# Rotary embedding in the attention block: partner-half exchange moved to DMA, with the key, query and prompt-split steps rescheduled around it

A Trainium2 kernel in Tile, reviewed for correctness before it was run.

## The reference

~~~python
import jax, jax.numpy as jnp
from jax import lax
import numpy as np
D_MODEL = 1024
BATCH = 1
SEQ = 128
DEPTH = 2
DEC_BATCH = 1
DEC_SEQ = 512
PAST_LEN = 128
GRID_W = 64
N_MOD = 9
D_FF = 2816
N_CM_LAYERS = (DEPTH + 1) // 2
N_ATTN_LAYERS = DEPTH // 2
CONV_CH = D_MODEL // 2
CONV_WIDTH = 31
SGU_CH = D_MODEL // 2
SGU_GROUPS = 4
CHUNK = 128
SGU_GC = SGU_CH // SGU_GROUPS
HEAD_DIM = 64
N_HEADS = D_MODEL // HEAD_DIM
N_KV_HEADS = 4
GROUP = N_HEADS // N_KV_HEADS
Q_DIM = N_HEADS * HEAD_DIM
KV_DIM = N_KV_HEADS * HEAD_DIM
BLOCK = 128
WINDOW = 128
ROPE_HALF = HEAD_DIM // 2
ROPE_BASE = 10000.0
EPS = 1e-6
NEG_INF = -1e30
ATTN_SCALE = HEAD_DIM ** -0.5
kernel_name = "hybrid_dit_conv_gmlp_swa_step"
def rms_norm(x, g):
    xf = x.astype(jnp.float32)
    y = xf * lax.rsqrt(jnp.mean(xf * xf, axis=-1, keepdims=True) + EPS)
    return (y * g.astype(jnp.float32)).astype(x.dtype)
def layer_norm(x, g, b):
    xf = x.astype(jnp.float32)
    mu = jnp.mean(xf, axis=-1, keepdims=True)
    var = jnp.mean(jnp.square(xf - mu), axis=-1, keepdims=True)
    y = (xf - mu) * lax.rsqrt(var + EPS)
    return (y * g.astype(jnp.float32) + b.astype(jnp.float32)).astype(x.dtype)
def modulation(cond, w_mod, b_mod):
    m = jax.nn.silu(cond) @ w_mod + b_mod
    return m.reshape(cond.shape[0], N_MOD, D_MODEL)
def pre(x, m, g, slot):
    h = rms_norm(x, g)
    return h * (1 + m[:, 3 * slot + 1][:, None, :]) + m[:, 3 * slot][:, None, :]
def residual(x, y, m, g, slot, weight):
    return x + weight * m[:, 3 * slot + 2][:, None, :] * rms_norm(y, g)
def swiglu(h, wg, wu, wd):
    return (jax.nn.silu(h @ wg) * (h @ wu)) @ wd
def conv_gmlp(h, w_in, conv_w, conv_b, cln_g, cln_b, sln_g, sln_b, sgu_w, sgu_b, w_out):
    B, T, _ = h.shape
    z = h @ w_in
    a_val, a_gate, u, v = jnp.split(z, [CONV_CH, 2 * CONV_CH, 2 * CONV_CH + SGU_CH], axis=-1)
    g = a_val * jax.nn.sigmoid(a_gate)
    g = lax.conv_general_dilated(
        g, conv_w[:, None, :], window_strides=(1,),
        padding=[(CONV_WIDTH // 2, CONV_WIDTH // 2)],
        dimension_numbers=('NWC', 'WIO', 'NWC'),
        feature_group_count=CONV_CH) + conv_b
    a_out = jax.nn.silu(layer_norm(g, cln_g, cln_b))
    u = jax.nn.gelu(u)
    v = layer_norm(jax.nn.gelu(v), sln_g, sln_b)
    vc = v.reshape(B, T // CHUNK, CHUNK, SGU_GROUPS, SGU_GC)
    vc = jnp.einsum('gpq,bnqgc->bnpgc', sgu_w, vc) + sgu_b.T[:, :, None]
    b_out = u * vc.reshape(B, T, SGU_CH)
    return jnp.concatenate([a_out, b_out], axis=-1) @ w_out
def split_qkv(z):
    B, T, _ = z.shape
    q = z[..., :Q_DIM].reshape(B, T, N_KV_HEADS, GROUP, HEAD_DIM)
    k = z[..., Q_DIM:Q_DIM + KV_DIM].reshape(B, T, N_KV_HEADS, HEAD_DIM)
    v = z[..., Q_DIM + KV_DIM:].reshape(B, T, N_KV_HEADS, HEAD_DIM)
    return q, k, v
def axial_angles(T):
    rows = T // GRID_W
    r = jnp.repeat(jnp.arange(rows), GRID_W).astype(jnp.float32)
    col = jnp.tile(jnp.arange(GRID_W), rows).astype(jnp.float32)
    inv_freq = jnp.power(ROPE_BASE, -jnp.arange(0, ROPE_HALF, 2, dtype=jnp.float32) / ROPE_HALF)
    return r[:, None] * inv_freq[None, :], col[:, None] * inv_freq[None, :]
def rope_half(xp, ang):
    T, F = ang.shape
    shp = (1, T) + (1,) * (xp.ndim - 3) + (F,)
    cos = jnp.cos(ang).reshape(shp).astype(xp.dtype)
    sin = jnp.sin(ang).reshape(shp).astype(xp.dtype)
    a, b = xp[..., :F], xp[..., F:]
    return jnp.concatenate([a * cos - b * sin, b * cos + a * sin], axis=-1)
def axial_rope(x, ang_r, ang_c):
    return jnp.concatenate([rope_half(x[..., :ROPE_HALF], ang_r),
                            rope_half(x[..., ROPE_HALF:], ang_c)], axis=-1)
def sink_softmax(s, sink):
    col = jnp.broadcast_to(sink.astype(jnp.float32).reshape(1, N_KV_HEADS, GROUP, 1, 1),
                           s.shape[:-1] + (1,))
    p = jax.nn.softmax(jnp.concatenate([s, col], axis=-1), axis=-1)
    return p[..., :-1]
def context_attention(q, k, v, sink):
    B, L = q.shape[:2]
    def one_block(i):
        qb = lax.dynamic_slice_in_dim(q, i * BLOCK, BLOCK, axis=1)
        s = jnp.einsum('bqkgd,bskd->bkgqs', qb, k).astype(jnp.float32) * ATTN_SCALE
        p = sink_softmax(s, sink).astype(v.dtype)
        return jnp.einsum('bkgqs,bskd->bqkgd', p, v)
    o = lax.map(one_block, jnp.arange(L // BLOCK))
    return jnp.moveaxis(o, 0, 1).reshape(B, L, Q_DIM)
def latent_attention(q, k, v, k_ctx, v_ctx, sink):
    B, T = q.shape[:2]
    pad = ((0, 0), (BLOCK, BLOCK), (0, 0), (0, 0))
    kpad = jnp.pad(k, pad)
    vpad = jnp.pad(v, pad)
    def one_block(i):
        start = i * BLOCK
        qb = lax.dynamic_slice_in_dim(q, start, BLOCK, axis=1)
        kb = lax.dynamic_slice_in_dim(kpad, start, 3 * BLOCK, axis=1)
        vb = lax.dynamic_slice_in_dim(vpad, start, 3 * BLOCK, axis=1)
        qpos = start + jnp.arange(BLOCK)
        kpos = start - BLOCK + jnp.arange(3 * BLOCK)
        valid = ((jnp.abs(qpos[:, None] - kpos[None, :]) <= WINDOW)
                 & (kpos[None, :] >= 0) & (kpos[None, :] < T))
        s_loc = jnp.einsum('bqkgd,bskd->bkgqs', qb, kb).astype(jnp.float32) * ATTN_SCALE
        s_loc = jnp.where(valid, s_loc, NEG_INF)
        s_ctx = jnp.einsum('bqkgd,bskd->bkgqs', qb, k_ctx).astype(jnp.float32) * ATTN_SCALE
        p = sink_softmax(jnp.concatenate([s_loc, s_ctx], axis=-1), sink).astype(v.dtype)
        return (jnp.einsum('bkgqs,bskd->bqkgd', p[..., :3 * BLOCK], vb)
                + jnp.einsum('bkgqs,bskd->bqkgd', p[..., 3 * BLOCK:], v_ctx))
    o = lax.map(one_block, jnp.arange(T // BLOCK))
    return jnp.moveaxis(o, 0, 1).reshape(B, T, Q_DIM)
def setup_inputs(seed: int = 0) -> dict:
    key = jax.random.key(seed)
    ks = iter(jax.random.split(key, 32))
    f32 = jnp.float32
    def nrm(shape, scale=1.0):
        return jax.random.normal(next(ks), shape, f32) * scale
    return {
        "x_prompt": nrm((BATCH, SEQ, D_MODEL)),
        "x_sample": nrm((DEC_BATCH, DEC_SEQ, D_MODEL)),
        "cache_k": nrm((DEC_BATCH, N_ATTN_LAYERS, PAST_LEN, N_KV_HEADS, HEAD_DIM)),
        "cache_v": nrm((DEC_BATCH, N_ATTN_LAYERS, PAST_LEN, N_KV_HEADS, HEAD_DIM)),
        "c": nrm((DEC_BATCH, D_MODEL)),
        "c_ctx": nrm((D_MODEL,)),
        "w_mod": nrm((DEPTH, D_MODEL, N_MOD * D_MODEL), D_MODEL ** -0.5),
        "b_mod": nrm((DEPTH, N_MOD * D_MODEL), 0.02),
        "norm_w": 1.0 + nrm((DEPTH, 6, D_MODEL), 0.02),
        "ffn_w_gate": nrm((DEPTH, 2, D_MODEL, D_FF), D_MODEL ** -0.5),
        "ffn_w_up": nrm((DEPTH, 2, D_MODEL, D_FF), D_MODEL ** -0.5),
        "ffn_w_down": nrm((DEPTH, 2, D_FF, D_MODEL), D_FF ** -0.5),
        "cm_w_in": nrm((N_CM_LAYERS, D_MODEL, 2 * CONV_CH + 2 * SGU_CH), D_MODEL ** -0.5),
        "cm_conv_w": nrm((N_CM_LAYERS, CONV_WIDTH, CONV_CH), CONV_WIDTH ** -0.5),
        "cm_conv_b": nrm((N_CM_LAYERS, CONV_CH), 0.02),
        "cm_conv_ln_g": 1.0 + nrm((N_CM_LAYERS, CONV_CH), 0.02),
        "cm_conv_ln_b": nrm((N_CM_LAYERS, CONV_CH), 0.02),
        "cm_sgu_ln_g": 1.0 + nrm((N_CM_LAYERS, SGU_CH), 0.02),
        "cm_sgu_ln_b": nrm((N_CM_LAYERS, SGU_CH), 0.02),
        "cm_sgu_w": nrm((N_CM_LAYERS, SGU_GROUPS, CHUNK, CHUNK), CHUNK ** -0.5),
        "cm_sgu_b": nrm((N_CM_LAYERS, SGU_GROUPS, CHUNK), 0.02),
        "cm_w_out": nrm((N_CM_LAYERS, CONV_CH + SGU_CH, D_MODEL), (CONV_CH + SGU_CH) ** -0.5),
        "attn_w_qkv": nrm((N_ATTN_LAYERS, D_MODEL, Q_DIM + 2 * KV_DIM), D_MODEL ** -0.5),
        "attn_w_o": nrm((N_ATTN_LAYERS, Q_DIM, D_MODEL), Q_DIM ** -0.5),
        "attn_sink": nrm((N_ATTN_LAYERS, N_HEADS), 0.5),
    }
def reference(x_prompt, x_sample, cache_k, cache_v, c, c_ctx, w_mod, b_mod, norm_w,
              ffn_w_gate, ffn_w_up, ffn_w_down, cm_w_in, cm_conv_w, cm_conv_b,
              cm_conv_ln_g, cm_conv_ln_b, cm_sgu_ln_g, cm_sgu_ln_b, cm_sgu_w, cm_sgu_b,
              cm_w_out, attn_w_qkv, attn_w_o, attn_sink):
    xp, xs = x_prompt, x_sample
    ang_r, ang_c = axial_angles(xs.shape[1])
    new_k, new_v = [], []
    for l in range(DEPTH):
        mp = modulation(c_ctx[None, :], w_mod[l], b_mod[l])
        ms = modulation(c, w_mod[l], b_mod[l])
        f1 = (ffn_w_gate[l, 0], ffn_w_up[l, 0], ffn_w_down[l, 0])
        xp = residual(xp, swiglu(pre(xp, mp, norm_w[l, 0], 0), *f1), mp, norm_w[l, 1], 0, 0.5)
        xs = residual(xs, swiglu(pre(xs, ms, norm_w[l, 0], 0), *f1), ms, norm_w[l, 1], 0, 0.5)
        hp = pre(xp, mp, norm_w[l, 2], 1)
        hs = pre(xs, ms, norm_w[l, 2], 1)
        j = l // 2
        if l % 2 == 0:
            cm = (cm_w_in[j], cm_conv_w[j], cm_conv_b[j], cm_conv_ln_g[j], cm_conv_ln_b[j],
                  cm_sgu_ln_g[j], cm_sgu_ln_b[j], cm_sgu_w[j], cm_sgu_b[j], cm_w_out[j])
            yp = conv_gmlp(hp, *cm)
            ys = conv_gmlp(hs, *cm)
        else:
            qp, kp, vp = split_qkv(hp @ attn_w_qkv[j])
            yp = context_attention(qp, kp, vp, attn_sink[j].reshape(N_KV_HEADS, GROUP)) @ attn_w_o[j]
            new_k.append(kp)
            new_v.append(vp)
            qs, ks_, vs = split_qkv(hs @ attn_w_qkv[j])
            qs = axial_rope(qs, ang_r, ang_c)
            ks_ = axial_rope(ks_, ang_r, ang_c)
            ys = latent_attention(qs, ks_, vs, cache_k[:, j], cache_v[:, j],
                                  attn_sink[j].reshape(N_KV_HEADS, GROUP)) @ attn_w_o[j]
        xp = residual(xp, yp, mp, norm_w[l, 3], 1, 1.0)
        xs = residual(xs, ys, ms, norm_w[l, 3], 1, 1.0)
        f2 = (ffn_w_gate[l, 1], ffn_w_up[l, 1], ffn_w_down[l, 1])
        xp = residual(xp, swiglu(pre(xp, mp, norm_w[l, 4], 2), *f2), mp, norm_w[l, 5], 2, 0.5)
        xs = residual(xs, swiglu(pre(xs, ms, norm_w[l, 4], 2), *f2), ms, norm_w[l, 5], 2, 0.5)
    return (xp, xs, jnp.stack(new_k, axis=1), jnp.stack(new_v, axis=1))
_first_inputs = setup_inputs
def setup_inputs(seed=0):
    import zlib
    import numpy as np
    out = dict(_first_inputs(seed))
    spreads = {}
    factors = {'cm_conv_b': 5.696,
     'cm_conv_ln_g': 6.669,
     'cm_conv_ln_b': 7.423,
     'cm_sgu_ln_g': 7.002,
     'cm_sgu_ln_b': 6.939,
     'cm_sgu_b': 6.693,
     'attn_sink': 8.0}
    for name, (base, spread) in spreads.items():
        noise = np.random.default_rng([zlib.crc32(name.encode()), seed]).standard_normal(out[name].shape)
        drawn = base * np.exp(spread * noise) if base else spread * noise
        out[name] = __import__('jax').numpy.asarray(drawn.astype(out[name].dtype))
    for name, factor in factors.items():
        out[name] = (out[name] * factor).astype(out[name].dtype)
    return out
_narrow_inputs = setup_inputs
def setup_inputs(seed=0):
    out = dict(_narrow_inputs(seed))
    wider = {'cm_conv_ln_g': 8.42,
     'cm_conv_ln_b': 7.35,
     'cm_sgu_ln_g': 8.2,
     'cm_sgu_ln_b': 8.2,
     'cm_sgu_b': 8.22}
    for name, times in wider.items():
        mean = out[name].mean()
        out[name] = (mean + times * (out[name] - mean)).astype(out[name].dtype)
    return out
_drawn_inputs = setup_inputs
def setup_inputs(seed=0):
    import zlib
    import numpy as np
    out = dict(_drawn_inputs(seed))
    spreads = {}
    factors = {}
    for name, (base, spread) in spreads.items():
        noise = np.random.default_rng([zlib.crc32(name.encode()), seed]).standard_normal(out[name].shape)
        drawn = base * np.exp(spread * noise) if base else spread * noise
        out[name] = __import__('jax').numpy.asarray(drawn.astype(out[name].dtype))
    for name, factor in factors.items():
        out[name] = (out[name] * factor).astype(out[name].dtype)
    return out
~~~

## The kernel before

This version passed the check below.

Parts that the change does not touch are left out, as marked.

~~~python
import numpy as np
import concourse.bass as bass
import concourse.tile as tile
from concourse import mybir
F32 = mybir.dt.float32
F32R = mybir.dt.float32r
BF16 = mybir.dt.bfloat16
I32 = mybir.dt.int32
AF = mybir.ActivationFunctionType
ALU = mybir.AluOpType
AX = mybir.AxisListType
P = 128
D = 1024
KC = 8
NT = 5
T = NT * P
NP = 128
NS = 512
FF = 2816
NJ = 22
CW = 31
HALF = CW // 2
SP = NP + HALF + NS
EPS = 1e-6
BIG = 1e30
HALVES = np.arange(64).reshape(2, 2, 16).transpose(1, 0, 2).reshape(64)
PARTS = [(0, 5), (5, 10), (10, 16), (16, 22)]
GA, GB = (0, 384), (384, 640)
GROUPS = [GA, GB]
PARTS7 = [(0, 4), (4, 10), (10, 16), (16, 22)]
HT = T // 2
# ... lines 32 to 46 left out
class InOrder:
    def __init__(self, tc, engine):
        self.tc, self.engine, self.last = tc, engine, None
    def __getattr__(self, name):
        method = getattr(self.engine, name)
        def call(*args, **kw):
            i = method(*args, **kw)
            if self.last is not None:
                self.tc.add_manual_dep(i.ins, self.last.ins.name, mybir.DependencyInfo(
# ... lines 56 to 64 left out
class Builder:
    def __init__(self, tc, a, ctx):
        self.tc, self.nc, self.a = tc, Core(tc), a
        self.n = 0
        pool = lambda name, bufs, **kw: ctx.enter_context(tc.tile_pool(name=name, bufs=bufs, **kw))
# ... lines 70 to 83 left out
    def const(self, shape, name, dt=F32):
        return self.cp.tile(shape, dt, tag=name, name=name)
    def act(self, dt=F32, w=T, lo=False):
        return self.actp.tile([P, w], dt, tag="actl" if lo else "acth", name=self.nm("act"))
    def pair(self, w=T):
        return self.act(F32R, w), self.act(F32R, w, lo=True)
    def w(self, width, dt=F32R, lo=False):
        return self.wp.tile([P, width], dt, tag="wl" if lo else "wh", name=self.nm("w"))
    def wpair(self, width):
        return self.w(width), self.w(width, lo=True)
    def raw(self, width):
        return self.rawp.tile([P, width], F32, tag="raw", name=self.nm("raw"))
    def tmp(self, width, dt=F32):
        return self.tmpp.tile([P, width], dt, tag="tmp", name=self.nm("tmp"))
    def sm(self, width, tag="sm", dt=F32):
        return self.smallp.tile([P, width], dt, tag=tag, name=self.nm(tag))
    def ps(self):
        return self.psp.tile([P, 512], F32, tag="ps", name=self.nm("ps"))
    def turn_region(self, name):
        if self.region is not None:
            self.region.release()
        self.region = self.tc.alloc_tile_pool(name=self.nm(name), bufs=1, reuse_waits="tile")
    def hold_xy(self, saved=None):
        self.turn_region("xy")
        mk = lambda shape, name: self.region.tile(shape, F32, tag=name, name=self.nm(name))
        X = mk([P, NT, D], "X")
# ... lines 110 to 122 left out
    def dram(self, shape, name):
        return self.rowp.tile(shape, F32, tag=self.nm(name), name=self.nm(name), bufs=1)
    def hold_sums(self):
        self.turn_region("sums")
        self.rawx = lambda: self.region.tile([P, D], F32, tag="rawx", name=self.nm("rawx"), bufs=2)
        side = lambda tag: self.region.tile([P, T], F32R, tag=tag, name=self.nm("sum"), bufs=8)
# ... lines 129 to 132 left out
    def table(self, func):
        self.nc.scalar.activation(out=self.sm(1, "table"), in_=self.ones[:, 0:1], func=func)
    def wload_ahead(self, dram, nblk, blk=P, pieces=1, small=False):
        n = nblk * blk
        cut = lambda u, i: u[:, i * n // pieces:(i + 1) * n // pieces]
# ... lines 138 to 171 left out
    def take(self, key, dram, nblk, blk=P):
        self.fetch(key, dram, nblk, blk)
        return self.fetched.pop(key)
    def mm3(self, out, w, x, first, last, **kw):
        mm = self.nc.tensor.matmul
        mm(out, w[0], x[0], start=first, stop=False, **kw)
# ... lines 178 to 185 left out
    def proj2(self, ws, h, g, inserts=None):
# ... lines 187 to 193 left out
        return [ps[:, :n] for ps in pss]
    def proj_tok(self, ps, h, w, t, ks=None):
        n = len(h)
        for k in ks or range(n):
            x = tuple(u[:, t * P:(t + 1) * P] for u in h[k])
            self.mm3(ps, x, w[k], k == 0, k == n - 1)
    def rsqrt_ops(self, ssq, scale, engine=None):
        V = self.nc.vector
# ... lines 202 to 252 left out
    def tail(self, last, nxt, fetches):
# ... lines 254 to 273 left out
        def resid(t):
# ... lines 275 to 277 left out
            V.tensor_tensor(out=x, in0=x, in1=y, op=ALU.add)
        def scale(t, on_act=False):
            if on_act:
                nc.scalar.activation(out=self.y[t], in_=self.x[t], func=AF.Copy, scale=rs["x", t])
# ... lines 282 to 429 left out
    def mod_chunk(self, l, ch):
# ... lines 431 to 433 left out
        for cond in range(2):
            scr = self.tmpp.tile([P, D], BF16, tag="modscr", name=self.nm("scr"), bufs=1)
# ... lines 436 to 438 left out
    def mod_final(self, l, slot, what):
        V = self.nc.vector
# ... lines 441 to 454 left out
    def gate_rows(self, l, slot, later=False):
# ... lines 456 to 458 left out
        row = self.smallp.tile([P, P], F32, tag="grow", name=self.nm("grow"), bufs=1)[:16]
        nc.scalar.activation(out=row, in_=ps[:16, :P], func=AF.Copy)
        rows = self.rowp.tile([1, 2 * D], F32, tag="grow", name=self.nm("grow"))
# ... lines 462 to 482 left out
    def block_sums(self, h, pair, sums, out):
        nc, V = self.nc, self.nc.vector
        a, b = slice(0, HT), slice(HT, T)
        t = {}
        def whole(n, c):
            t[n] = self.tmp(T)
            hi, lo = (u.bitcast(F32) for u in h[c])
            V.tensor_tensor(out=t[n], in0=hi, in1=lo, op=ALU.add)
        def first():
            t[2] = self.tmp(T)
            V.tensor_tensor(out=t[2][:, a], in0=t[0][:, a], in1=t[0][:, b], op=ALU.subtract)
# ... lines 494 to 504 left out
    def ffn(self, l, i, h, lead, nxt, fetches, started=None):
# ... lines 506 to 548 left out
        def load_up(j):
            n = min(2, ends[j] - j)
            r = raws["u", j] = self.raw(n * 512)
            nc.sync.dma_start(out=r.rearrange("p (j m) -> p j m", j=n),
                              in_=a["ws"][l, i, j:j + n, :, 1024:1536].rearrange("j p m -> p j m"))
        def parts(pr):
            return [tuple(u[:, n * 512:n * 512 + 512] for u in pr) for n in range(pr[0].shape[-1] // 512)]
        def halves(what, j, *names):
# ... lines 557 to 581 left out
        def product(n, j, ps, start, stop):
            w = wts.pop((n, j))
            for p in range(4):
                self.mm3(ps, tuple(u[:, p * P:(p + 1) * P] for u in w), moving[n](p), start and p == 0, stop and p == 3,
                         skip_group_check=True)
        fh, sh = slice(0, HT), slice(HT, T)
        copy = lambda o, x: nc.scalar.activation(out=o, in_=x, func=AF.Copy)
        def p1(j):
            A[j] = self.ps()[:, :HT]
            product(1, j, A[j], True, True)
        def e1(j):
            sp[j], up[j] = self.tmp(T), self.tmp(T)
            copy(sp[j][:, fh], A[j])
        def p6(j):
            product(6, j, A[j], False, True)
        def e6(j):
            copy(up[j][:, fh], A[j])
        def p5(j):
            product(5, j, A[j], False, True)
        def e5(j):
            copy(up[j][:, sh], A[j])
        def p3(j):
            product(3, j, A[j], False, True)
        def e3(j):
            nc.scalar.activation(out=sp[j][:, sh], in_=A.pop(j), func=AF.Silu)
# ... lines 607 to 615 left out
        def e7(j):
            V.tensor_tensor(out=up[j][:, sh], in0=E[j], in1=up[j][:, sh], op=ALU.subtract)
        def p4(j):
            product(4, j, E[j], False, True)
        def e4(j):
            V.tensor_tensor(out=up[j][:, fh], in0=E.pop(j), in1=up[j][:, fh], op=ALU.subtract)
            s, u = sp.pop(j), up.pop(j)
            V.tensor_tensor(out=s, in0=s, in1=u, op=ALU.mult)
# ... lines 624 to 628 left out
        def wpieces(half, j0, j1):
            res = []
            def piece(j):
                m = min(2, j1 - j)
                res.extend(self.wload(a["wd"][l, i, j:j + m, :, half * 512:half * 512 + 512].rearrange("j p m -> p j m"), m, 512))
            return [lambda j=j: piece(j) for j in range(j0, j1, 2)], res
        tops = [f for p in range(4) for f in self.block_sums(h, p, sums, out)]
# ... lines 636 to 684 left out
        def down(j0, j1, pi, wd):
# ... lines 686 to 697 left out
            for half in range(2):
                for t in range(NT):
# ... lines 700 to 702 left out
                    elif t == 0:
                        two = self.ps(), self.ps()
                        for ks in (range(n), [n]):
                            for u in range(2):
                                self.proj_tok(two[u], gp, wd, u, ks)
                        ps = two[0]
                    else:
                        ps = two[1]
                    o = self.tmp(512)
                    copy(o, ps)
                    nc.gpsimd.dma_start(out=ys[t, half], in_=o, **(dict(accum_op=ALU.add) if pi else {}))
# ... lines 714 to 764 left out
    def last_products(self, xs, ws, xsel=lambda x, t: tuple(u[:, t * P:(t + 1) * P] for u in x)):
        def last(t, by_half=False):
            pss = [self.ps(), self.ps()]
            def step(k, halves=(0, 1)):
                for half in halves:
                    self.mm3(pss[half], xsel(xs[k], t), ws[k][half], k == 0, k == len(xs) - 1)
            def add(half):
                ys = self.y[t][:, half * 512:half * 512 + 512]
                self.nc.vector.tensor_tensor(out=ys, in0=ys, in1=pss[half], op=ALU.add)
            K = range(len(xs))
# ... lines 775 to 780 left out
    def conv_gmlp(self, h, lead, nxt, fetches):
        nc, a = self.nc, self.a
        V = nc.vector
# ... lines 784 to 793 left out
        def conv_unit(c, g, inserts=None):
# ... lines 795 to 800 left out
            if new:
                V.memset(gc[:, NP:NP + HALF], 0.0)
            t = self.tmp(g[1] - g[0])
            nc.scalar.activation(out=t, in_=pg, func=AF.Sigmoid)
            for s, e, cond in segs(*g):
# ... lines 806 to 820 left out
        NE = CW + 1
        def shifted(c):
            gc = gcs[c]
            pr = self.act(w=4 * (NP + NE - 4), lo=True).rearrange("p (q w) -> p q w", q=4)
            o = 2560 + 2 * SP + T
            sa = [self.Y[:, o:o + NS + NE - 4]] + [self.act(w=NS + NE - 4, lo=True) for _ in range(3)]
            nc.gpsimd.memset(pr, 0.0)
            for q in range(4):
                nc.gpsimd.memset(sa[q], 0.0)
                for s in range(4):
                    src = gc[32 * q:32 * q + 32, :]
                    j0 = HALF - s
                    rows = slice(32 * s, 32 * s + 32)
                    w = pr.shape[-1]
                    nc.sync.dma_start(out=pr[rows, q, j0:min(j0 + NP, w)], in_=src[:, 0:min(NP, w - j0)])
                    w = sa[q].shape[-1]
                    nc.sync.dma_start(out=sa[q][rows, j0:min(j0 + NS, w)],
                                      in_=src[:, NP + HALF:NP + HALF + min(NS, w - j0)])
            wst = self.w(D, F32, lo=True).rearrange("p (q m j) -> p q m j", q=4, j=32)
            for q in range(4):
                nc.pool.tensor_tensor(out=wst[:, q], in0=self.e32.unsqueeze(1).to_broadcast([P, 8, 32]),
                                        in1=self.cws[:, c - 2, q, :].unsqueeze(2).to_broadcast([P, 8, 32]), op=ALU.mult)
            sh[c] = pr, sa, wst
        def conv_mm(c):
            pr, sa, wst = sh.pop(c)
            acc = self.act(w=SP)
            for o, n in ((NP + HALF, NS), (0, NP)):
                ps = self.ps()
                for m in range(8):
# ... lines 850 to 876 left out
        def norm_v(t):
            v = vs[t]
            V.tensor_scalar(out=v, in0=v, scalar1=ag[0][:, t, 0:1], scalar2=rs[:, t:t + 1],
                            op0=ALU.subtract, op1=ALU.mult)
        bp, ap = [], []
        def mix(c, copy=lambda out, x: nc.scalar.activation(out=out, in_=x, func=AF.Copy)):
            pair = self.pair()
            bp.append(pair)
            fs = []
            for g in GROUPS:
                n = g[1] - g[0]
                ps = self.ps()
                for t in range(g[0] // P, g[1] // P):
                    o = t * P - g[0]
                    nc.tensor.matmul(ps[:, o:o + P], vs[t][:, c * P:(c + 1) * P], self.sguw[:, c, :],
                                     start=True, stop=True)
                t = self.tmp(n)
                hi, lo = (v[:, g[0]:g[1]] for v in pair)
                def add(t=t, ps=ps, n=n):
# ... lines 896 to 903 left out
                def low(t=t, hi=hi, lo=lo):
                    V.tensor_tensor(out=lo, in0=t, in1=hi.bitcast(F32), op=ALU.subtract)
                fs.append((add, mul, low))
            return [f for fs in zip(*fs) for f in fs]
# ... lines 908 to 939 left out
        u_unit(1, lambda g: tap(5))
        tap(len(taps) - 4)
        rs = self.rsqrt(ag[0][:, :, 1], 1.0)
        load, parts = self.first_products(a["wout"], bp)
        u_unit(2, lambda g: tap(2))
        for f in load(0) + load(1):
# ... lines 946 to 968 left out
        late = []
        for fs in [mix(c, nc.pool.tensor_copy) for c in (2, 3)]:
            for f in fs[:4]:
                f()
            late += fs[4:]
        def turn_back(c):
# ... lines 975 to 981 left out
            hi, lo = ap[c]
            nc.pool.tensor_copy(hi, conv[c][:, :T])
            late.append(lambda: V.tensor_tensor(out=lo, in0=conv[c][:, :T], in1=hi.bitcast(F32), op=ALU.subtract))
        wa = []
        for n, f in enumerate(parts):
            f()
            if n in (1, 2, 3):
                turn_back(n - 1)
            if n == 3:
                turn_back(3)
            if n > 3:
                wa.append(self.wload(a["wout"][2 + len(wa)], 2, 512))
                for f in late[:2]:
                    late.pop(0)()
            if n == 2:
                self.gate_rows(0, 1)
        return self.tail(self.last_products(bp[2:] + ap, wa), nxt, fetches)
    def first_products(self, dram, xs, xsel=lambda x, t: tuple(u[:, t * P:(t + 1) * P] for u in x), **kw):
        ws = {}
        def load(half):
            ops, ws[half] = self.wload_ahead(dram[0:2, :, half * 512:half * 512 + 512].rearrange("j p m -> p j m"),
                                             2, 512, **kw)
            return ops
        def part(t, half):
            ps = self.ps()
            for k in range(2):
                self.mm3(ps, xsel(xs[k], t), ws[half][k], k == 0, k == 1)
            self.nc.scalar.activation(out=self.y[t][:, half * 512:half * 512 + 512], in_=ps, func=AF.Copy)
        return load, [lambda t=t, half=half: part(t, half) for t in range(NT) for half in range(2)]
    def att_weight(self, i):
        return ("qk", i), self.a["wqkv"][i], KC
    def rope(self, s, pos, on_act=False):
        nc, V = self.nc, self.nc.vector
        t = self.tmp(pos.stop - pos.start)
        shaped = lambda u: u if len(s.shape) == 2 else u.rearrange("p (t q) -> p t q", q=P)
        sin, cos, t = (shaped(u) for u in (self.rsin[:, pos], self.rcos[:, pos], t))
        sides = [(slice(o, o + 32), slice(o ^ 32, (o ^ 32) + 32)) for o in range(0, P, 32)]
        first = [lambda: nc.pool.tensor_tensor(out=s, in0=s, in1=cos, op=ALU.mult)]
        if on_act:
            swap = [lambda r=r, q=q: nc.scalar.activation(out=t[r], in_=s[q], func=AF.Copy) for r, q in sides]
            first.append(lambda: nc.pool.tensor_tensor(out=t, in0=t, in1=sin, op=ALU.mult))
        else:
            swap = [lambda r=r, q=q: V.tensor_tensor(out=t[r], in0=s[q], in1=sin[q], op=ALU.mult) for r, q in sides]
        return swap + first, lambda: V.tensor_tensor(out=s, in0=s, in1=t, op=ALU.subtract if on_act else ALU.add)
    def attention(self, h, lead, nxt, fetches):
        nc, a = self.nc, self.a
        V = nc.vector
        wts = {}
        Q = self.Y.rearrange("p (t i q) -> p t i q", i=KC, q=P)
        ks = [self.act() for _ in range(2)]
        kpr = self.tmp(2 * P)
        SIDE = slice(0, 64), slice(64, P)
        def weights(i):
            if i not in wts:
                wts[i] = self.take(*self.att_weight(i))
            return wts[i]
        def evac(ps, i, g):
            if i < 8:
                nc.scalar.activation(out=Q[:, g[0] // P:g[1] // P, i, :], in_=ps.rearrange("p (t q) -> p t q", q=P),
                                     func=AF.Copy, scale=-0.125)
            elif g == GA:
                n = i - 8
                nc.scalar.activation(out=kpr[:, n * P:n * P + P], in_=ps[:, :P], func=AF.Copy)
                nc.scalar.activation(out=ks[n][:, 0:2 * P], in_=ps[:, P:], func=AF.Copy)
            else:
                nc.scalar.activation(out=ks[i - 8][:, 3 * P:], in_=ps, func=AF.Copy)
        def unit(i, g):
            evac(self.proj(weights(i), h, g), i, g)
        def unit2(i, j, g, inserts=None):
            for ps, n in zip(self.proj2([weights(i), weights(j)], h, g, inserts), (i, j)):
                evac(ps, n, g)
        last_rope = []
        def rope(s, pos, on_act=False):
            ops = []
            def first():
                f, add = self.rope(s, pos, on_act)
                ops.extend(f)
                ops.pop(0)()
                last_rope.append(add)
            yield first
            for _ in range(5 if on_act else 4):
                yield lambda: ops.pop(0)()
            yield lambda: last_rope.pop(0)() if len(last_rope) > 1 else None
        def rope_q(i, on_act=False):
            return rope(Q[:, 1:, i, :], slice(0, NS), on_act)
        def rope_k(n):
            return [f for half in range(2) for f in rope(ks[n][:, 3 * P * half:3 * P * half + 2 * P],
                                                         slice(2 * P * half, 2 * P * half + 2 * P))]
        def run(*ops):
            for u in ops:
                for f in u:
                    f()
        pr = lambda u: u.rearrange("p (c k) -> p c k", c=2)
        def split_prompt():
            for e in range(2):
                r = SIDE[e]
                for o in SIDE:
                    nc.scalar.activation(out=dup0[o, :, e, :], in_=pr(kpr[r]), func=AF.Copy)
                V.tensor_tensor(out=pr(kl0[r]), in0=pr(kpr[r]), in1=dup0[r, :, e, :].bitcast(F32), op=ALU.subtract)
        def split_keys(c):
            for e in range(2):
                r = SIDE[e]
                for o in SIDE:
                    nc.scalar.activation(out=kst[2 * c + e][o], in_=ks[c][r], func=AF.Copy)
                V.tensor_tensor(out=kl[c][r], in0=ks[c][r], in1=kst[2 * c + e][r].bitcast(F32), op=ALU.subtract)
        unit2(8, 9, GA, lead[0])
        unit2(0, 1, GA, lead[1])
        self.setup_att()
        unit2(2, 3, GA, lead[2])
        for n in range(2):
            nc.sync.dma_start(out=a["o_k"][:, n, :], in_=kpr[:, n * P:n * P + P])
            nc.sync.dma_start(out=ks[n][:, 2 * P:3 * P], in_=a["cachek"][:, n * P:n * P + P])
        unit2(8, 9, GB, lead[3])
        kst0, kl0 = self.act(F32R, 512), self.act(F32R, 256, lo=True)
        dup0 = kst0.rearrange("p (c e k) -> p c e k", c=2, e=2)
        kst = [self.act(F32R, lo=n % 2) for n in range(4)]
        kl = [self.act(F32R, lo=True) for n in range(2)]
        weights(4)
        unit(0, GB)
        run(rope_k(0))
        unit(1, GB)
        weights(5)
        run(rope_k(1))
        unit(2, GB)
        split_prompt()
        run(rope_q(0))
        unit(3, GB)
        weights(6)
        run(rope_q(1))
        unit(4, GA)
        split_keys(0)
        unit(4, GB)
        weights(7)
        run(rope_q(2))
        unit(5, GA)
        split_keys(1)
        unit(5, GB)
        wv = [p for kk in range(2) for p in self.wload(a["wqkvv"][kk], 4, 256)]
        vs = self.vtok
        run(rope_q(3))
        unit(6, GA)
        run(rope_q(4))
        unit(6, GB)
        def v_tile(t):
            ps = self.ps()
            for k in range(KC):
                yield lambda k=k: self.mm3(ps[:, :256], tuple(u[:, t * P:(t + 1) * P] for u in h[k]), wv[k],
                                           k == 0, k == KC - 1)
            yield lambda: nc.scalar.activation(out=vs[t], in_=ps[:, :256], func=AF.Copy)
            if t == 0:
                nc.sync.dma_start(out=a["o_v"], in_=vs[0])
        steps = [(t, i) for t in range(NT) for i in range(KC)]
        qs, sc, st, pts, pos, op, ess, later = ({} for _ in range(8))
        def window(t):
            if t == 0:
                return slice(0, P), None, [vs[0]]
            blocks = [vs[1], vs[2], self.vctx, vs[3], vs[4]]
            b0, b1, m0 = ((0, 3, 3), (0, 4, 1), (1, 5, 1), (2, 5, 0))[t - 1]
            return slice(b0 * P, b1 * P), slice(m0 * P, (m0 + b1 - b0) * P), blocks[b0:b1]
        def prepare(t, engine=None):
            qs[t] = self.wpair(D)
            st[t] = tuple(self.sm(16, n) for n in ("nmx", "ssum"))
            ops = [], []
            for hf in range(2):
                q, *u = (u[:, hf * 512:hf * 512 + 512] for u in (self.y[t], *qs[t]))
                for r, o, v in zip(SIDE, SIDE[::-1], u):
                    if engine is None:
                        ops[0].append(lambda q=q, r=r, v=v: nc.scalar.activation(out=v[r], in_=q[r], func=AF.Copy))
                    else:
                        ops[0].append(lambda q=q, r=r, v=v: engine.tensor_copy(v[r], q[r]))
                    ops[1].append(lambda q=q, r=r, o=o, v=v: V.tensor_tensor(
                        out=v[o], in0=q[r], in1=v[r].bitcast(F32), op=ALU.subtract))
            return ops
        def scores(m):
# ... lines 1156 to 1159 left out
            pss = [self.ps()[:, :nk] for _ in range(2)]
            qc = slice(i * P, (i + 1) * P)
            both = [dup0[:, i // 4, e, :] if t == 0 else kst[2 * (i // 4) + e][:, cols] for e in range(2)]
            low = kl0[:, (i // 4) * P:(i // 4 + 1) * P] if t == 0 else kl[i // 4][:, cols]
            for e in range(2):
                mm(pss[e], qs[t][e][:, qc], both[e], start=True, stop=False)
            for e in range(2):
                mm(pss[e], qs[t][e][SIDE[e], qc], low[SIDE[e]], start=False, stop=True)
            p = self.raw(2 * nk)
            ps = [p[:, e * nk:(e + 1) * nk] for e in range(2)]
# ... lines 1170 to 1180 left out
            def exp():
# ... lines 1182 to 1186 left out
                if i % 4 == 3:
                    r = slice(2 * i - 6, 2 * i + 2)
                    es = ess[t, i // 4] = self.sm(8, "es")
                    V.tensor_tensor(out=es, in0=nm[:, r], in1=self.nsink[:, r], op=ALU.subtract)
                    nc.scalar.activation(out=es, in_=es, func=AF.Exp)
                    def inverse():
                        V.tensor_tensor(out=es, in0=es, in1=ssum[:, r], op=ALU.add)
                        V.reciprocal(es, es)
                        wide = self.tmpp.tile([P, 512], F32, tag="modscr", name=self.nm("wide"), bufs=1)
                        nc.pool.tensor_copy(wide.rearrange("p (a b) -> p a b", a=8),
                                              es.unsqueeze(2).to_broadcast([P, 8, 64]))
                        ess[t, i // 4] = wide
                    later.setdefault(m - 1, []).append(inverse)
            return exp
        def transposes(m):
            t, i = steps[m]
            for e in range(2):
                p = sc[m][e]
                nk = p.shape[-1]
                if i % 2 == 0:
                    u = self.tmp(2 * nk) if t == 0 else self.w(2 * nk, F32, lo=bool(e))
                    pts.setdefault(m // 2, []).append(u)
                dst = pts[m // 2][e].rearrange("p (n j q) -> p n j q", j=2, q=P)[:, :, i % 2, :]
# ... lines 1210 to 1215 left out
                else:
                    nc.scalar.activation(out=dst, in_=src, func=AF.Copy)
            sc.pop(m)
        def values(m):
# ... lines 1220 to 1222 left out
            hf = i // 4
            if (t, hf) not in pos:
                pos[t, hf] = self.ps()
            o = slice((i % 4 - 1) * P, (i % 4 + 1) * P)
            for n, vt in enumerate(vl):
                for e in range(2):
                    hv = (2 * hf + e) * 64
                    nc.tensor.matmul(pos[t, hf][SIDE[e], o], vt[:, hv:hv + 64], two[e][:, n * 2 * P:(n + 1) * 2 * P],
                                     start=n == 0, stop=n == len(vl) - 1)
            return outs(t, hf) if i % 4 == 3 else []
        def outs(t, hf):
            wide, z = ess.pop((t, hf)), pos.pop((t, hf))
            def turn():
                ps = self.ps()
                for n in range(4):
                    nc.tensor.transpose(ps[:, n * P:(n + 1) * P], wide[:, n * P:(n + 1) * P], self.ident)
                nc.scalar.activation(out=wide, in_=ps, func=AF.Copy)
            def low():
                hi, lo = op[t, hf]
                V.tensor_tensor(out=lo, in0=z, in1=hi.bitcast(F32), op=ALU.subtract)
            def high():
                op[t, hf] = self.pair(512)
                nc.scalar.activation(out=op[t, hf][0], in_=z, func=AF.Copy)
            return [turn, lambda: V.tensor_tensor(out=z, in0=z, in1=wide, op=ALU.mult), high, low]
        def xsel(k, t):
            return tuple(u[:, (k % 4) * P:(k % 4 + 1) * P] for u in op[t, k // 4])
        load, parts = self.first_products(a["wo"], [0, 1], xsel, pieces=2, small=True)
        wa = []
        def load_wa():
            wa.append(self.wload(a["wo"][2 + len(wa)], 2, 512))
        n = len(steps)
        fill = [f for t in range(1, NT) for f in v_tile(t)]
        unit(7, GA)
        up, low = prepare(0)
        run(up, low)
        unit(7, GB)
        scores(0)()
        scores(1)()
        run(v_tile(0))
        def leftover():
            for i in (5, 6, 7):
                yield from rope_q(i, i == 6)
            yield lambda: last_rope.pop(0)()
            up, low = prepare(1)
            yield from up
            yield from low
        extra = leftover()
        slow = []
        for m in range(n + 4):
            if m % 8 == 5 and m < n - 12:
                slow = [f for u in prepare(m // 8 + 2, nc.pool) for f in u]
            if m == n - 11:
                slow = load(0) + load(1)
            if m == n - 5:
                ops, res = self.wload_ahead(a["wo"][2], 2, 512, 2, True)
                wa.append(res)
                slow += ops
            if m == n - 1:
                fill = parts
            exp = scores(m + 2) if m + 2 < n else None
            for _ in range(5 if m < 8 else 1):
                if fill:
                    fill.pop(0)()
            if m < n:
                transposes(m)
            if exp:
                exp()
            for _ in range(6):
                next(extra, lambda: None)()
            if m != n - 11 and slow:
                slow.pop(0)()
            if 0 < m <= n and m % 2 == 0:
                for k, f in enumerate(values(m - 1)):
                    later.setdefault(m + (1, 2, 2, 3)[k], []).append(f)
            for f in later.pop(m, ()):
                f()
            if m == 8:
                while fill:
                    fill.pop(0)()
        self.gate_rows(1, 1)
        while fill:
            fill.pop(0)()
            if len(wa) < 6:
                load_wa()
        return self.tail(self.last_products(list(range(2, KC)), wa, xsel), nxt, fetches)
    def setup(self):
        nc, a = self.nc, self.a
        ld = nc.gpsimd.dma_start
        self.hold_xy()
        ccol = self.const([P, KC, 2], "ccol")
        nc.sync.dma_start(out=ccol, in_=a["ccol"])
        self.ident = self.const([P, P], "ident")
        nc.sync.dma_start(out=self.ident, in_=a["ident"])
        for t in range(NT):
            nc.sync.dma_start(out=self.x[t], in_=a["x"][t])
        self.csil = self.w(KC * 32, F32).rearrange("p (k n) -> p k n", k=KC)
        nc.vector.memset(self.csil, 0.0)
        nc.scalar.activation(out=self.csil[:, :, 0:2], in_=ccol, func=AF.Silu)
# ... lines 1321 to 1331 left out
    def setup_cbc(self):
        nc, a = self.nc, self.a
        self.cbc = self.cp.tile([P, 2, D], F32, tag="big", name="cbc")
        for i in range(2):
            nc.sync.dma_start(out=self.cbc[:, i, :], in_=a["crow"][i:i + 1, :].to_broadcast([P, D]))
        nc.scalar.activation(out=self.cbc, in_=self.cbc, func=AF.Silu)
    def start(self):
        nc, a = self.nc, self.a
        V = nc.vector
# ... lines 1341 to 1343 left out
        xt = [blocks[:, :, c, :] for c in range(KC)]
        by_tile = lambda u: u.rearrange("p (t q) -> p t q", t=u.shape[-1] // P)
        raws, W, acc, parts = {}, {}, {}, {}
        spare = {3: self.cp.tile([P, 2 * D], F32, tag="big", name="big0"),
                 4: self.ggrow.rearrange("p a b -> p (a b)")}
        def mod_load(c):
            for n in range(4):
                u = raws[c, n] = spare[c][:, 512 * n:512 * n + 512] if c in spare else self.act(w=512, lo=n % 2)
                nc.sync.dma_start(out=u, in_=a["wmod0"][c, n])
        def load(w, j):
            ops, W[w, j] = self.wload_ahead(a[w][0, 0, j], KC)
# ... lines 1355 to 1367 left out
        def scale(t, r):
            if t % 2:
                nc.scalar.activation(out=self.y[t], in_=self.x[t], func=AF.Copy, scale=r)
            else:
                V.tensor_scalar_mul(self.y[t], self.x[t], r)
        def evac(g, c):
            ps = self.turn(g, c)
            out = xt[c][:, g[0]:g[-1] + 1]
            if c % 2:
                nc.scalar.activation(out=out, in_=by_tile(ps), func=AF.Copy)
            else:
                V.tensor_copy(out, by_tile(ps))
        def mod_sums(c):
            ps = self.ps()
            for k in range(KC):
                q = k % 4
                nc.tensor.matmul(ps[32 * q:32 * q + 32, :2 * P], self.csil[:, k, :],
                                 raws[c, k // 2][:, (k % 2) * 256:(k % 2) * 256 + 256], start=k < 4, stop=k > 3)
            part = parts[c] = self.tmp(2 * P)
            V.tensor_copy(part, ps[:, :2 * P])
        def mod_scale(c):
            ps = self.ps()
            part = parts.pop(c)
            for i in range(2):
                nc.tensor.matmul(ps[:, 2 * i:2 * i + 2], part[:, i * P:(i + 1) * P], self.sel, start=True, stop=True)
# ... lines 1393 to 1397 left out
        def modulate(c):
            V.tensor_scalar(out=xt[c][:, 0], in0=xt[c][:, 0], scalar1=G[:, 0, c:c + 1],
                            scalar2=shift[:, 0, c:c + 1], op0=ALU.mult, op1=ALU.add)
            nc.scalar.activation(out=xt[c][:, 1:], in_=xt[c][:, 1:], func=AF.Identity,
                                 scale=G[:, 1, c:c + 1], bias=shift[:, 1, c:c + 1])
            nc.scalar.activation(out=by_tile(h[c][0]), in_=xt[c], func=AF.Copy)
        def lower(c):
            V.tensor_tensor(out=by_tile(h[c][1]), in0=xt[c], in1=by_tile(h[c][0].bitcast(F32)), op=ALU.subtract)
        def mul(j, g, c):
            for w in ("wg", "wu"):
# ... lines 1408 to 1459 left out
    def setup_conv(self):
        nc, a = self.nc, self.a
        ld = nc.gpsimd.dma_start
        def mk(shape, name, src):
            t = self.const(shape, name)
            ld(out=t, in_=src)
            return t
# ... lines 1467 to 1491 left out
    def setup_att(self):
        nc, a = self.nc, self.a
        ld = nc.gpsimd.dma_start
        g = self.ggrow.rearrange("p a b -> p (a b)")
        self.rcos, self.rsin, self.mask, self.nsink = g[:, 0:512], g[:, 512:1024], g[:, 1024:1792], g[:, 1792:1808]
        big = self.cp.tile([P, 2 * D], F32, tag="big", name="attc")
        self.cbc = None
        self.vctx, self.vtok = big[:, 0:256], [big[:, 256 * b:256 * b + 256] for b in range(1, 6)]
        ld(out=self.rsin, in_=a["rsin"])
        ld(out=self.rcos, in_=a["rcos"])
        ld(out=self.nsink, in_=a["sink"].to_broadcast([P, 16]))
        ld(out=self.mask, in_=a["mask"])
# ... lines 1504 to 1527 left out
def build(tc, a):
    from contextlib import ExitStack
    with ExitStack() as ctx:
        Builder(tc, a, ctx).program()
def layout(x_prompt, x_sample, cache_k, cache_v, c, c_ctx, w_mod, b_mod, norm_w,
# ... lines 1533 to 1535 left out
    A = np.asarray
    C = np.ascontiguousarray
# ... lines 1538 to 1548 left out
    def kxm(w):
        *b, K, M = w.shape
        n = len(b)
        w = w.reshape(*b, K // P, P, M // P, P)
        w = w.transpose(*range(n), n + 2, n + 1, n, n + 3)
# ... lines 1554 to 1565 left out
    f["e32"] = np.tile(np.eye(32, dtype=np.float32), (4, 1))
# ... lines 1567 to 1588 left out
    inv = np.power(np.float32(10000.0), -np.arange(0, 32, 2, dtype=np.float32) / np.float32(32)).astype(np.float32)
    pos = np.arange(NS)
    ang = np.stack([(pos // 64).astype(np.float32)[:, None] * inv, (pos % 64).astype(np.float32)[:, None] * inv])
    d = HALVES[np.arange(P) % 64]
    angd = ang[d // 32, :, d % 16].astype(np.float32)
    sign = np.where(d % 32 < 16, np.float32(1), np.float32(-1))[:, None]
    f["rcos"], f["rsin"] = np.cos(angd).astype(np.float32), (sign * np.sin(angd)).astype(np.float32)
    i, j = np.arange(P)[:, None], np.arange(P)[None, :]
    o = np.zeros((P, P))
# ... lines 1598 to 1600 left out
OUTS = {"o_x": (NT, P, D), "o_k": (P, 2, P), "o_v": (P, 256)}
def unlayout(r):
# ... lines 1603 to 1605 left out
    C = np.ascontiguousarray
    return C(y[None, :NP]), C(y[None, NP:]), C(k), C(v)
def kernel(**inputs):
    import concourse.bacc as bacc
    from concourse.bass_utils import run_bass_kernel_spmd
    arrays = layout(**inputs)
    nc = bacc.Bacc("TRN2", target_bir_lowering=False, num_devices=1)
    aps = {k: nc.dram_tensor(k, v.shape, mybir.dt.from_np(v.dtype), kind="ExternalInput").ap()
           for k, v in arrays.items()}
    for k, s in OUTS.items():
        aps[k] = nc.dram_tensor(k, s, F32, kind="ExternalOutput").ap()
# ... lines 1617 to 1621 left out
~~~

## The change

The rotary step needs each 32-partition half next to its partner. Four SBUF-to-SBUF DMAs on the sync queue now fetch the partner rows into a temporary, and three full-width Vector operations finish the rotation, in place of quadrant-shifted multiplies on Vector or copies on Scalar, and full-width multiplies on Pool. The DMAs for each head are issued as soon as its projection is evacuated, and the arithmetic runs one or two units later so that the transfer is hidden. Both halves of a key share one temporary, and `leftover` carries only heads 6 and 7 at three steps per trip.

~~~diff
--- before.py
+++ after.py
@@ -1009,21 +1009,23 @@
             self.nc.scalar.activation(out=self.y[t][:, half * 512:half * 512 + 512], in_=ps, func=AF.Copy)
         return load, [lambda t=t, half=half: part(t, half) for t in range(NT) for half in range(2)]
     def att_weight(self, i):
         return ("qk", i), self.a["wqkv"][i], KC
-    def rope(self, s, pos, on_act=False):
+    def rope(self, parts):
         nc, V = self.nc, self.nc.vector
-        t = self.tmp(pos.stop - pos.start)
-        shaped = lambda u: u if len(s.shape) == 2 else u.rearrange("p (t q) -> p t q", q=P)
-        sin, cos, t = (shaped(u) for u in (self.rsin[:, pos], self.rcos[:, pos], t))
-        sides = [(slice(o, o + 32), slice(o ^ 32, (o ^ 32) + 32)) for o in range(0, P, 32)]
-        first = [lambda: nc.pool.tensor_tensor(out=s, in0=s, in1=cos, op=ALU.mult)]
-        if on_act:
-            swap = [lambda r=r, q=q: nc.scalar.activation(out=t[r], in_=s[q], func=AF.Copy) for r, q in sides]
-            first.append(lambda: nc.pool.tensor_tensor(out=t, in0=t, in1=sin, op=ALU.mult))
-        else:
-            swap = [lambda r=r, q=q: V.tensor_tensor(out=t[r], in0=s[q], in1=sin[q], op=ALU.mult) for r, q in sides]
-        return swap + first, lambda: V.tensor_tensor(out=s, in0=s, in1=t, op=ALU.subtract if on_act else ALU.add)
+        whole = self.tmp(sum(pos.stop - pos.start for _, pos in parts))
+        ops, at = [], 0
+        for s, pos in parts:
+            n = pos.stop - pos.start
+            shaped = lambda u: u if len(s.shape) == 2 else u.rearrange("p (t q) -> p t q", q=P)
+            sin, cos, t = (shaped(u) for u in (self.rsin[:, pos], self.rcos[:, pos], whole[:, at:at + n]))
+            at += n
+            for o in range(0, P, 32):
+                nc.sync.dma_start(out=t[o:o + 32], in_=s[o ^ 32:(o ^ 32) + 32])
+            ops += [lambda t=t, sin=sin: V.tensor_tensor(out=t, in0=t, in1=sin, op=ALU.mult),
+                    lambda s=s, cos=cos: V.tensor_tensor(out=s, in0=s, in1=cos, op=ALU.mult),
+                    lambda s=s, t=t: V.tensor_tensor(out=s, in0=s, in1=t, op=ALU.subtract)]
+        return ops
     def attention(self, h, lead, nxt, fetches):
         nc, a = self.nc, self.a
         V = nc.vector
         wts = {}
@@ -1049,25 +1051,13 @@
             evac(self.proj(weights(i), h, g), i, g)
         def unit2(i, j, g, inserts=None):
             for ps, n in zip(self.proj2([weights(i), weights(j)], h, g, inserts), (i, j)):
                 evac(ps, n, g)
-        last_rope = []
-        def rope(s, pos, on_act=False):
-            ops = []
-            def first():
-                f, add = self.rope(s, pos, on_act)
-                ops.extend(f)
-                ops.pop(0)()
-                last_rope.append(add)
-            yield first
-            for _ in range(5 if on_act else 4):
-                yield lambda: ops.pop(0)()
-            yield lambda: last_rope.pop(0)() if len(last_rope) > 1 else None
-        def rope_q(i, on_act=False):
-            return rope(Q[:, 1:, i, :], slice(0, NS), on_act)
+        def rope_q(i):
+            return self.rope([(Q[:, 1:, i, :], slice(0, NS))])
         def rope_k(n):
-            return [f for half in range(2) for f in rope(ks[n][:, 3 * P * half:3 * P * half + 2 * P],
-                                                         slice(2 * P * half, 2 * P * half + 2 * P))]
+            return self.rope([(ks[n][:, 3 * P * half:3 * P * half + 2 * P], slice(2 * P * half, 2 * P * half + 2 * P))
+                              for half in range(2)])
         def run(*ops):
             for u in ops:
                 for f in u:
                     f()
@@ -1096,33 +1086,42 @@
         dup0 = kst0.rearrange("p (c e k) -> p c e k", c=2, e=2)
         kst = [self.act(F32R, lo=n % 2) for n in range(4)]
         kl = [self.act(F32R, lo=True) for n in range(2)]
         weights(4)
+        keys = [rope_k(n) for n in range(2)]
+        split_prompt()
         unit(0, GB)
-        run(rope_k(0))
+        q0 = rope_q(0)
+        run(keys[0])
         unit(1, GB)
         weights(5)
-        run(rope_k(1))
+        q1 = rope_q(1)
+        run(keys[1])
         unit(2, GB)
-        split_prompt()
-        run(rope_q(0))
+        run(q0)
+        q2 = rope_q(2)
         unit(3, GB)
         weights(6)
-        run(rope_q(1))
+        run(q1)
+        q3 = rope_q(3)
         unit(4, GA)
         split_keys(0)
         unit(4, GB)
         weights(7)
-        run(rope_q(2))
+        run(q2)
+        q4 = rope_q(4)
         unit(5, GA)
         split_keys(1)
         unit(5, GB)
+        q5 = rope_q(5)
         wv = [p for kk in range(2) for p in self.wload(a["wqkvv"][kk], 4, 256)]
         vs = self.vtok
-        run(rope_q(3))
+        run(q3)
         unit(6, GA)
-        run(rope_q(4))
+        run(q4)
         unit(6, GB)
+        q6 = rope_q(6)
+        run(q5)
         def v_tile(t):
             ps = self.ps()
             for k in range(KC):
                 yield lambda k=k: self.mm3(ps[:, :256], tuple(u[:, t * P:(t + 1) * P] for u in h[k]), wv[k],
@@ -1255,15 +1254,15 @@
         unit(7, GA)
         up, low = prepare(0)
         run(up, low)
         unit(7, GB)
+        q7 = rope_q(7)
         scores(0)()
         scores(1)()
         run(v_tile(0))
         def leftover():
-            for i in (5, 6, 7):
-                yield from rope_q(i, i == 6)
-            yield lambda: last_rope.pop(0)()
+            yield from q6
+            yield from q7
             up, low = prepare(1)
             yield from up
             yield from low
         extra = leftover()
@@ -1286,9 +1285,9 @@
             if m < n:
                 transposes(m)
             if exp:
                 exp()
-            for _ in range(6):
+            for _ in range(3):
                 next(extra, lambda: None)()
             if m != n - 11 and slow:
                 slow.pop(0)()
             if 0 < m <= n and m % 2 == 0:
~~~

## The check

The check is the build for the chip, then a run in the instruction-level simulator with its race detector on. The run must end, and the outputs must be finite and agree with the reference within bounds. The ways it can end:

A. it passes
B. a data race: two accesses to the same memory (SBUF, PSUM or DRAM) that nothing orders, a PSUM bank conflict among them
C. a semaphore race: a wait that different increments can meet, or an increment or clear that is not ordered with a wait and can change what the wait sees
D. deadlock or hang: instructions wait on each other for ever, whether the build finds the cycle, the simulator stops, or the run times out
E. NaN or inf turns up in an output or on the way
F. wrong values: finite, but they differ from the reference by more than the check allows
G. a read of memory that was never written or still holds another tile's data, or an access out of bounds
H. the build refuses the kernel: no space, an operand or instruction that the hardware rules do not allow, or a check of the builder such as low-precision accumulation
I. the chip stops the program with an error

## The review, before the run

**Algebra.** The old Vector path formed `s[q]*sin[q]` and added it. The old `on_act` path copied `s[q]`, multiplied by `sin` at the destination, and subtracted. The new code is the second form for every head: `t[o:o+32] = s[o ^ 32 ...]`, `t*sin`, `s*cos`, `s - t`. `rsin` carries +1 where `d % 32 < 16` and -1 otherwise, and `HALVES` puts the partner 32 partitions away, so this gives a·cos − b·sin and b·cos + a·sin. Head 6 already used this form in the passing version.

**Readiness of the sources.** The DMAs are now emitted when `rope` is called, so each call must follow both evacuations.
- `rope_k` comes after `unit2(8, 9, GB, lead[3])`. The halves 0:256 and 384:640 skip the cache columns 256:384.
- `q0` to `q3` each follow `unit(i, GB)`, and their GA parts came from `unit2`.
- `q4` to `q7` each follow `unit(i, GA)` and `unit(i, GB)`.

**Order inside one rotation.** `s*cos` overwrites what the DMAs read, and `t*sin` reads what they write. Both operations are traced after the DMAs, so Tile sees the write-after-read and the read-after-write. The SBUF-to-SBUF copies in `shifted` already rely on this mechanism. The lambdas bind `t`, `s`, `sin` and `cos` as defaults, and `shaped` is consumed inside its own loop trip.

**Readers of the rotated data.** `split_keys(0)` and `split_keys(1)` follow `run(keys[0])` and `run(keys[1])`. `prepare(1)` reads `y[1]` only after `q6` and `q7` inside `leftover`; heads 0 to 5 are run earlier. `prepare(2)` starts at m = 5.

**Step count in the loop.** `extra` holds 3 + 3 + 8 = 14 steps. At three per trip it ends in trip m = 4. `scores(8)`, the first user of `qs[1]`, is emitted at m = 6. The old count was 28 steps at six per trip, also ending at m = 4. `qs[1]` is now first written at m = 2 instead of m = 3. No other `wh` or `wl` tile is first written between, because `transposes` uses `self.tmp` while t == 0.

**Slots of tag "tmp".** This place deserves the least trust, since the `bufs` count is not shown and the rotation temporaries now live longer.
- Before the loop: `kpr`, k0, k1 make three. `split_prompt` then frees `kpr`, and k0, k1, q0 make three. After `run(keys[0])` there are k1, q0, q1. Later q3, q4, q5 make three, then q5 and q6, then q6 and q7.
- At m = 0: q6, q7 and two transposed tiles make four. q6 ends at m = 0 and q7 at m = 1.
- At m = 2: two old and two new transposed tiles make four, and `values(1)` frees two.

In program order the old loop held six at m = 2: four transposed tiles, plus q5 and q6 and then q6 and q7. The loop's peak pressure falls. The small rise before the loop stays below that peak, and each release hangs only on earlier work. The widest new temporary is 512 columns, and other `tmp` tiles are 640.

**Early `split_prompt`.** It needs `kpr` from the GA unit plus `kst0` and `kl0`, both already declared. No other `acth` or `actl` tile is first written between its old and new places, so the slot order is unchanged.

**Sync queue.** A swap DMA may hold up later weight loads while it waits for an evacuation. Each such evacuation uses weights requested earlier, so no cycle forms.

**Operand rules.** The DMAs are fp32 to fp32, so there is no cast on the hardware queue. Shapes match at [32, 256] or [32, 4, 128], with the last dimension contiguous and partitions only in dim 0. Both SBUF inputs of each Vector operation start at partition 0, which removes the old shifted writes. The eight DMAs of a key, or four of a query, fill every byte of `whole` that is read. PSUM use is unchanged.

**Leftover names.** `last_rope`, the `on_act` of `rope` and the old signature have no remaining user in the visible code.

Chances: A 90%, B 2%, C 1%, D 3%, E 0.5%, F 1.5%, G 0.5%, H 1%, I 0.5%

Forecast: A

## The result

The version passed the check. It also gave the right result on a Trainium2 chip.

## Why

**The exchange reads finished data.** The four copies per part `nc.sync.dma_start(out=t[o:o + 32], in_=s[o ^ 32:(o ^ 32) + 32])` are emitted when `rope` is called, not when its operations run. Every call therefore has to follow the last evacuation of its source.

The calls do. `keys = [rope_k(n) for n in range(2)]` comes after `unit2(8, 9, GB, lead[3])`. `q0` to `q3` follow their GB units, and `q4` to `q7` follow both their GA and GB units.

Had `q4 = rope_q(4)` been placed before `unit(4, GB)`, the copies would have fetched older contents for the last two token tiles. The later evacuation would only have been ordered after that read. The likely outcome is wrong values with no race, because the tracked order would be the wrong one (not run).

**The in-place update cannot overtake the copies.** `s*cos` overwrites bytes that the copies read, and `t*sin` reads bytes that they write. Both are traced after the copies, so Tile orders them. Per the Trainium skill's DMA page, data has landed only at the full completion count, and no explicit wait appears in this code; the waits are Tile's. Emitting `s*cos` before the copies would have exchanged already scaled rows (not run).

**The sign matches the table.** The new code fetches the partner first and multiplies by `sin` at the destination, so it has to end in `op=ALU.subtract`. The old Vector path multiplied at the source and ended in `ALU.add`. Keeping `add` would have flipped the sine term for every head (not run).

**The closures are bound.** Each key makes two trips of `for s, pos in parts`. The defaults `t=t, sin=sin`, `s=s, cos=cos` and `s=s, t=t` fix each trip's views. Without them all six operations of a key would have acted on the second half (not run).

**The trip budget still fits.** `extra` now yields 3 + 3 + 8 = 14 steps. At `for _ in range(3)` it is spent in trip m = 4, and `exp = scores(m + 2)` first needs `qs[1]` at m = 6. At one step per trip, `prepare(1)` would have been called only after `scores(8)` had looked up `qs[1]`. At two, the last two `low` operations would have been emitted after `scores(8)`, but they fill columns 512 to 1023, which `scores(12)` is the first to read (neither was run).

**Slots of tag "tmp".** Counted in code order over the lines shown, before the loop at most three are live: `kpr` with two key temporaries, and later q3, q4 and q5. In the loop at most four are live: q6, q7 and two transposed tiles at m = 0, or four transposed tiles at m = 2. The passing version held six at m = 2: four transposed tiles and the temporaries of two heads, since heads 5 to 7 were rotated inside the loop and each addition waited in `last_rope` for the next head. Issuing the copies early lengthens each temporary's life, but now both remaining heads are finished by m = 1, before the second pair of transposed tiles. Starting all eight query exchanges before finishing any would have held eight or more at once.

**Moved `split_prompt`.** It reads `kpr`, which the GA unit fills, and writes `dup0` and `kl0`, declared just above. No other `acth` or `actl` tile is first written between the new place and the old one in the lines shown.

**What is not settled.** The `bufs` counts, the queue used inside `fetch` and the tile use inside `proj` are in lines left out. The margin in slots is therefore not shown, only that the build found no deadlock. No timings are shown, so it is unknown whether the exchange is hidden or faster.

## On a chip

This version also gave the right result on a Trainium2 chip, so correctness there is not open for the run made. What a simulator pass leaves open is real DMA completion timing: the skill's DMA page says transfers through the same engine are not ordered with each other, so safety rests on the waits that Tile places, among them those before `t*sin` and `s*cos`. Speed on the chip rests on nothing shown.

## The review in hindsight

The forecast of A was right. The deciding step was "each call must follow both evacuations", worked through for the keys and all eight queries, together with "Both operations are traced after the DMAs". These two close the main hazard of the change, a source read at call time and then updated in place.

The sign check was also sound: it tied the new form to the `on_act` path that head 6 already used. The slot comparison of four against six in the loop follows from the code and answers the deadlock suspicion as far as the visible lines allow.

One small gap is real. For the moved `split_prompt` the review checked its operands and that "the slot order is unchanged". It did not ask when the slots of `kst0` and `kl0` come free, which also matters when a first write moves earlier. The run shows that it did no harm.

## What to carry to other kernels

When a helper starts to issue its transfers at call time and returns only the arithmetic, check every call site against the last write of its source, and check that every in-place update is traced after the copies. Recount live tiles per tag in code order, since early issue lengthens their lives. When work is spread over loop trips, recompute the step total and compare the trip in which it ends with the trip of the first reader.
